# A change to a kernel

A Trainium2 kernel in Tile for eight cores. Each change is traced through the code before it is run; then its result is given, and at the end why.

## The inputs

From the reference program:

~~~python
D_MODEL = 1024
BATCH = 1
SEQ = 512
DEPTH = 2
N_MIXERS = 2
N_RET = (DEPTH + 1) // 2
N_FOX = DEPTH // 2
D_PLE = 256
D_FF = 2816
EPS = 1e-6
RET_DK = 256
RET_HEADS = D_MODEL // RET_DK
RET_DV = 2 * RET_DK
RET_CHUNK = 128
ROPE_BASE = 10000.0
RET_IN = RET_HEADS * (2 * RET_DK + 2 * RET_DV)
FOX_DH = 64
FOX_HEADS = D_MODEL // FOX_DH
FOX_BLOCK = 128
FOX_IN = 3 * FOX_HEADS * FOX_DH + FOX_HEADS
kernel_name = "hybrid_retention_forgetting_attention_macaron"
_drawn_inputs = setup_float32
def setup_float32(seed: int = 0) -> dict:
    key = jax.random.key(0)
    ks = jax.random.split(key, 14)
    f32 = jnp.float32
    nrm = lambda k, shape, fan: jax.random.normal(k, shape, f32) * (fan ** -0.5)
    return {
        "x": jax.random.normal(ks[0], (BATCH, SEQ, D_MODEL), f32),
        "p": jax.random.normal(ks[1], (DEPTH, BATCH, SEQ, D_PLE), f32),
        "norm_w": 1.0 + 0.02 * jax.random.normal(ks[2], (DEPTH, 4, D_MODEL), f32),
        "ffn_w_in": nrm(ks[3], (DEPTH, 2, D_MODEL, 2 * D_FF), D_MODEL),
        "ffn_w_out": nrm(ks[4], (DEPTH, 2, D_FF, D_MODEL), D_FF),
        "ret_w_in": nrm(ks[5], (N_RET, D_MODEL, RET_IN), D_MODEL),
        "ret_gn_w": 1.0 + 0.02 * jax.random.normal(ks[6], (N_RET, RET_HEADS, RET_DV), f32),
        "ret_w_out": nrm(ks[7], (N_RET, RET_HEADS * RET_DV, D_MODEL), RET_HEADS * RET_DV),
        "fox_w_in": nrm(ks[8], (N_FOX, D_MODEL, FOX_IN), D_MODEL),
        "fox_b_f": jax.random.uniform(ks[9], (N_FOX, FOX_HEADS), f32, 1.0, 4.0),
        "fox_w_out": nrm(ks[10], (N_FOX, D_MODEL, D_MODEL), D_MODEL),
        "ple_w_proj": nrm(ks[11], (DEPTH, D_PLE, D_MODEL), D_PLE),
        "ple_w_gate": nrm(ks[12], (DEPTH, D_MODEL, D_MODEL), D_MODEL),
        "final_norm_w": 1.0 + 0.02 * jax.random.normal(ks[13], (D_MODEL,), f32),
    }
def setup_float32(seed=0):
    import zlib
    import numpy as np
    out = dict(_drawn_inputs(seed))
    spreads = {}
    factors = {}
    for name, (base, spread) in spreads.items():
        noise = np.random.default_rng([zlib.crc32(name.encode()), seed]).standard_normal(out[name].shape)
        drawn = base * np.exp(spread * noise) if base else spread * noise
        out[name] = __import__('jax').numpy.asarray(drawn.astype(out[name].dtype))
    for name, factor in factors.items():
        out[name] = (out[name] * factor).astype(out[name].dtype)
    return out
def setup_inputs():
    return {k: jnp.asarray(v).astype(jnp.bfloat16) for k, v in setup_float32(0).items()}
~~~

## The kernel

This version passes the check below. Parts that the changes do not touch are left out, as marked.

~~~python
import numpy as np
import ml_dtypes
import concourse.bass as bass
from concourse import mybir
F32 = mybir.dt.float32
BF = mybir.dt.bfloat16
I32 = mybir.dt.int32
AF = mybir.ActivationFunctionType
# ... lines 9 to 15 stand in the diff
MAGIC = 0x5F3759DF
ALL = ("core_a", "core_b", "hbm")
def input_shard_spec():
    return {
        "ffn_w_out": (None, None, ALL, None),
        "ret_gn_w": (None, ("core_a", "core_b"), "hbm"),
        "ret_w_out": (None, ALL, None),
        "fox_b_f": (None, ALL),
        "fox_w_out": (None, ALL, None),
    }
def _tables():
    t = {}
    half = 128
    inv = (10000.0 ** (-np.arange(half, dtype=np.float32) / np.float32(half))).astype(np.float32)
# ... lines 30 to 34 left out
    dec = np.where(x[None] >= 0, np.exp(lg[:, None, None] * np.maximum(x, 0)[None]), 0.0) / 16.0
    t["dec"] = np.repeat(dec, 2, axis=0).astype(np.float32)
    sel = np.zeros((8, 128, 8), np.float32)
    for c in range(8):
        sel[c, :, (c // 2) * 2:(c // 2) * 2 + 2] = 1.0
    t["sel"] = sel
    t["ident"] = np.eye(128, dtype=np.float32)
    t["tri"] = (np.arange(128)[:, None] <= np.arange(128)[None, :]).astype(np.float32)
    t["nmask"] = np.where(np.arange(128)[None, :] <= np.arange(128)[:, None], 0.0, -1e30).astype(np.float32)
    ep = np.zeros((128, 128), np.float32)
    rem = np.float32(EPS)
    for i in range(3):
        pc = rem.astype(ml_dtypes.bfloat16).astype(np.float32)
        ep[i] = pc
        rem = np.float32(rem - pc)
# ... lines 50 to 55 left out
def kernel(tc, ins, outs):
# ... lines 57 to 60 left out
    dr = {
        "cos": nc.inline_tensor(tb["cos"], name="t_cos"),
        "sin": nc.inline_tensor(tb["sin"], name="t_sin"),
        "dec": nc.inline_tensor(tb["dec"], name="t_dec"),
        "sel": nc.inline_tensor(tb["sel"], name="t_sel"),
        "identf": nc.inline_tensor(tb["ident"], name="t_identf"),
        "identb": nc.inline_tensor(tb["ident"].astype(bf16), name="t_identb"),
        "tri": nc.inline_tensor(tb["tri"], name="t_tri"),
        "nmask": nc.inline_tensor(tb["nmask"].astype(bf16), name="t_nmask"),
        "eps": nc.inline_tensor(tb["eps"].astype(bf16), name="t_eps"),
        "sel6": nc.inline_tensor(tb["sel6"].astype(bf16), name="t_sel6"),
    }
    import contextlib
    es = contextlib.ExitStack()
    with es:
# ... lines 76 to 93 stand in the diff
        W = {}
        MB = 1 << 20
        queue = []
        key = [None]
        def ld(out, in_, nbytes):
            queue.append((out, in_, nbytes, key[0]))
        def need(k):
            last = max((i for i, q in enumerate(queue) if q[3] == k), default=-1)
            for _ in range(last + 1):
                o, i, n, _k = queue.pop(0)
                S.dma_start(out=o, in_=i)
        def pump(budget=None, after=None):
            while queue and (budget is None or budget > 0):
                o, i, n, _k = queue.pop(0)
                ins_ = S.dma_start(out=o, in_=i)
                if after is not None:
                    tc.add_manual_dep(ins_.ins, after.ins.name, mybir.DependencyInfo(
# ... lines 111 to 117 stand in the diff
            kk = 8 // split
            for i in range(split):
                for h in range(2):
                    ld(wi[:, h, kk * i:kk * i + kk, :],
                       src[:, kk * i:kk * i + kk, bass.ds(pid * 352 + 2816 * h, 352)], 0.69 * MB / split)
            wo = wt([128, 3, 1024], BF, "wo", 2)
            ld(wo[:, 0:2, :], ins["ffn_w_out"][l, j, 0:256, :].rearrange("(k p) d -> p k d", p=128), 0.5 * MB)
# ... lines 125 to 136 stand in the diff
        sel = wt([128, 8], F32, "sel")
        identf = wt([128, 128], F32, "identf")
        epsb = wt([128, 128], BF, "epsb")
        tri = wt([128, 128], F32, "tri")
        nmask = wt([128, 128], BF, "nmask")
        sel6 = wt([6, 2, 128], BF, "sel6")
        ld(epsb[:], dr["eps"][:], 0)
        key[0] = "ret"
        wr = wt([128, 8, 4, 256], BF, "big", 3)
        rs = ins["ret_w_in"][0].rearrange("(k p) f -> p k f", p=128)
        hd = pid // 2
        for k2 in range(2):
            ks = slice(4 * k2, 4 * k2 + 4)
            ld(wr[:, ks, 0, :], rs[:, ks, bass.ds(hd * 256, 256)], 0.25 * MB)
            ld(wr[:, ks, 1, :], rs[:, ks, bass.ds(hd * 256 + 1024, 256)], 0.25 * MB)
            ld(wr[:, ks, 2, :], rs[:, ks, bass.ds(pid * 256 + 2048, 256)], 0.25 * MB)
            ld(wr[:, ks, 3, :], rs[:, ks, bass.ds(pid * 256 + 4096, 256)], 0.25 * MB)
        ld(cos[:], dr["cos"][:], 0.25 * MB)
        ld(sin[:], dr["sin"][:], 0.25 * MB)
        ld(dec[:], dr["dec"][bass.ds(pid, 1)].rearrange("o p f -> (o p) f"), 0.25 * MB)
        ld(sel[:], dr["sel"][bass.ds(pid, 1)].rearrange("o p f -> (o p) f"), 0)
        ld(identf[:], dr["identf"][:], 0.06 * MB)
        gnw = wt([128, 2], BF, "gnw")
        for i in range(2):
            ld(gnw[:, i:i + 1], ins["ret_gn_w"][0, 0, 128 * i:128 * i + 128].rearrange("(p o) -> p o", o=1), 0)
        wro = wt([128, 2, 1024], BF, "wro")
        ld(wro[:], ins["ret_w_out"][0].rearrange("(k p) d -> p k d", p=128), 0.5 * MB)
        pump()
        load_ffn(0, 1)
        def load_ple(l):
# ... lines 167 to 175 stand in the diff
                ld(wg[:, 2 * i:2 * i + 2, :], src[:, 2 * i:2 * i + 2, :], 0.5 * MB)
            W["wg", l] = wg
            W["wpj", l] = wpj
            W["po", l] = po
        load_ple(0)
        wf = wt([128, 8, 386], BF, "wf")
        wfo = wt([128, 1024], BF, "wfo")
        bfc = wt([128, 2], BF, "bfc")
        def load_fox():
            key[0] = "fox"
            fs = ins["fox_w_in"][0].rearrange("(k p) f -> p k f", p=128)
            for i in range(3):
                ld(wf[:, :, 128 * i:128 * i + 128], fs[:, :, bass.ds(pid * 128 + 1024 * i, 128)], 0.4 * MB)
            ld(wf[:, :, 384:386], fs[:, :, bass.ds(pid * 2 + 3072, 2)], 0.1 * MB)
            ld(wfo[:], ins["fox_w_out"][0], 0.25 * MB)
            ld(bfc[:], ins["fox_b_f"][0:1, :].to_broadcast([128, 2]), 0)
            ld(tri[:], dr["tri"][:], 0.06 * MB)
            ld(nmask[:], dr["nmask"][:], 0.03 * MB)
            ld(sel6[:], dr["sel6"][:], 0)
        onesb = wt([128, 128], BF, "onesb")
        V.memset(onesb[:], 1.0)
        onesk = wt([128, 128], BF, "onesk")
        V.memset(onesk[:], 1.0 / 1024)
        onesf = wt([128, 128], F32, "onesf")
        V.memset(onesf[:], 1.0)
        def psA():
            return pp.tile([128, 512], F32, name="psA", bufs=4)
        def psO():
# ... lines 204 to 209 stand in the diff
            V.tensor_scalar(y[:].bitcast(I32), x.bitcast(I32), -0.5, float(MAGIC), op0=OP.mult, op1=OP.add)
            for it in range(iters):
                V.tensor_tensor(a[:], y[:], y[:], op=OP.mult)
                V.scalar_tensor_tensor(a[:], a[:], -0.5, x, op0=OP.mult, op1=OP.mult)
                V.scalar_tensor_tensor(out_ap if it == iters - 1 else y[:], a[:], 1.5, y[:], op0=OP.add, op1=OP.mult)
        nwT = wt([128, 9, 8], F32, "nwT")
# ... lines 216 to 253 stand in the diff
            def mv(self, k):
                return self.t[:, k, :]
        class XG:
            def __init__(self, t):
# ... lines 258 to 285 stand in the diff
            V.tensor_tensor(xn[:], hw[:], r[:].unsqueeze(1).to_broadcast([128, 8, TL]), op=OP.mult)
# ... lines 287 to 345 stand in the diff
                for gu in range(2):
                    for k in range(8):
                        P.matmul(pg[0:mm, gu * T:gu * T + T], wi[:, gu, k, 128 * m:128 * m + mm], X_.mv(k),
                                 start=(k == 0), stop=(k == 7))
# ... lines 350 to 357 stand in the diff
                kts.append((lambda dt, m=m, mm=mm: wo[0:mm, m, 128 * dt:128 * dt + 128], hid[0:mm, m, :]))
            yield from out_proj(s, kts, 0.25)
        kT = wt([128, 2, 512], BF, "kT")
        vR = wt([128, 4, 256], BF, "vR")
        gnh = wt([128, 2], F32, "gnh")
        def ret(s):
# ... lines 364 to 373 stand in the diff
                    for k in range(8):
                        P.matmul(p1[:, hf * T:hf * T + T], wr[:, k, i, 128 * hf:128 * hf + 128], X_.mv(k),
# ... lines 376 to 460 stand in the diff
        lf = wt([128, 4, 2], F32, "lf")
        pcs = wt([6, 512], BF, "pcs")
        def fox(s):
# ... lines 464 to 471 stand in the diff
                for k in range(8):
                    P.matmul(pq[:, i * T:i * T + T], wf[:, k, 128 * i:128 * i + 128], X_.mv(k),
# ... lines 474 to 620 stand in the diff
            done.add((s, name))
            if all((q, name) in done for q in range(NS)):
                if name == "ffn00":
                    load_ffn(1, 0)
                    load_fox()
                elif name == "ret":
                    ple_proj(0)
                    load_ple(1)
                elif name == "ffn01":
                    load_ffn(1, 1)
# ... lines 631 to 641 stand in the diff
                yield from norm_ag(s, l * 4 + 1)
                yield from (ret if l == 0 else fox)(s)
                mark(s, "ret" if l == 0 else "fox")
                yield from norm_ag(s, l * 4 + 2)
                yield from ffn(s, l, 1)
                mark(s, f"ffn{l}1")
                yield from ple(s, l)
                mark(s, f"ple{l}")
                if l == 0:
                    yield from norm_ag(s, 4)
                else:
                    yield from final(s)
        gens = [stream(s) for s in range(NS)]
        ready = [0.0] * NS
        urgent = [False] * NS
        t, last = 0.0, 0
        live = set(range(NS))
# ... lines 659 to 669 left out
~~~

## The check

Each version is built for the chip and then run in the instruction-level simulator with its race detector on. The run must end, and the outputs must be finite and agree with the reference within bounds. A version can fail by a data race, a semaphore race, a deadlock, NaN or inf, wrong values, a read of memory that it has not written, or a refusal by the build. The simulator fills memory that was never written with NaN and refuses most reads of bytes that still belong to an earlier tile. Tile gives a tile its slot at its first write; tiles of one tag take their slots in the order in which the code first writes them, while other ready work may be reordered; a deadlock over slots is found when the kernel is built. The race detector takes semaphore waits and drains, with what follows from them, as order. Queue order serves between TensorE's matmuls and transposes, except in the row-tile case below; on another engine it does not order a compute instruction's write after an earlier compute instruction's read, whatever the distance. It also counts as data races, when nothing orders them, two engines on one PSUM bank and 32-partition quadrant, reads included; two matmuls from different row tiles of one tiling mode into one bank and quadrant; and two Pool instructions in which different Q7 cores both read or both write the same 16 partitions, the cores being counted from each operand's start partition. A wait on an engine's compute instruction covers its earlier compute instructions. Most reads of SBUF or PSUM bytes last written under another tensor's name are refused, padding included.

## Change 1, to the kernel above

~~~diff
--- before.py
+++ after.py
@@ -9,7 +9,7 @@
 OP = mybir.AluOpType
 AX = mybir.AxisListType
 G = [list(range(8))]
-NS = 2
+NS = 4
 T = 512 // NS
 TL = T // 8
 EPS = 1e-6
@@ -76,18 +76,21 @@
         wp = es.enter_context(tc.sbuf_pool(name="wp", bufs=1))
         ap = es.enter_context(tc.sbuf_pool(name="ap", bufs=2))
         pp = es.enter_context(tc.psum_pool(name="pp", bufs=1))
-        pid = nc.sync.partition_id()
         V, A, P, S = nc.vector, nc.scalar, nc.tensor, nc.sync
         ET = mybir.EngineType
         es.enter_context(tc.manual_schedule(engines={ET.PE, ET.Activation, ET.DVE, ET.Pool, ET.SP}))
         def wt(shape, dt, name, bufs=1):
             return wp.tile(shape, dt, name=name, bufs=bufs)
         xt = wt([128, 4, 1024], BF, "big", 3)
-        xo = ap.tile([TL, NS, 1024], BF, name="xg0", bufs=1)
-        nw = ap.tile([9, 1024], BF, name="rota")
+        xo = wt([NS * TL, 1024], BF, "xo")
+        nw = wt([9, 1024], BF, "nw")
         identb = wt([128, 128], BF, "identb")
-        for t in range(2):
-            A.dma_start(out=xt[:, t, :], in_=ins["x"][0, 128 * t:128 * t + 128, :])
+        for t in range(1):
+            S.dma_start(out=xt[:, t, :], in_=ins["x"][0, 128 * t:128 * t + 128, :])
+        pid = nc.sync.partition_id()
+        warm = wt([128, 1], F32, "warm")
+        V.memset(warm[:], 0.0)
+        A.activation(warm[:], warm[:], AF.Tanh)
         A.dma_start(out=identb[:], in_=dr["identb"][:])
         A.dma_start(out=nw[0:8, :], in_=ins["norm_w"].rearrange("l n d -> (l n) d"))
         A.dma_start(out=nw[8:9, :], in_=ins["final_norm_w"].rearrange("(o d) -> o d", o=1))
@@ -111,7 +114,7 @@
                         mybir.DependencyClass.Sync, mybir.DependencyReason.DATA), reason="load pacing")
                 if budget is not None:
                     budget -= n
-        def load_ffn(l, j, split=1):
+        def load_ffn(l, j, split=2):
             key[0] = ("ffn", l, j)
             wi = wt([128, 2, 8, 352], BF, "wi", 2)
             src = ins["ffn_w_in"][l, j].rearrange("(k p) f -> p k f", p=128)
@@ -125,12 +128,15 @@
             ld(wo[0:96, 2, :], ins["ffn_w_out"][l, j, 256:352, :], 0.19 * MB)
             W["wi", l, j] = wi
             W["wo", l, j] = wo
-        load_ffn(0, 0, split=2)
+        load_ffn(0, 0)
+        for t in range(1, 4):
+            queue.insert(3 + t, (xt[:, t, :], ins["x"][0, 128 * t:128 * t + 128, :], 0, None))
+        def own(dst, src):
+            S_ = src.rearrange("(s c i) d -> s c i d", s=NS, i=TL)
+            for s in range(NS):
+                ld(dst[s * TL:s * TL + TL, :], S_[s, bass.ds(pid, 1)].rearrange("o i d -> (o i) d"), 0)
+        own(xo, ins["x"][0])
         pump()
-        for t in range(2, 4):
-            ld(xt[:, t, :], ins["x"][0, 128 * t:128 * t + 128, :], 0)
-        for s in range(NS):
-            ld(xo[:, s, :], ins["x"][0, bass.ds(pid * TL + s * T, TL), :], 0)
         cos = wt([128, 512], F32, "cos")
         sin = wt([128, 512], F32, "sin")
         dec = wt([128, 512], F32, "dec")
@@ -167,9 +173,8 @@
             key[0] = ("ple", l)
             wpj = wt([128, 2, 1024], BF, "wpj")
             ld(wpj[:], ins["ple_w_proj"][l].rearrange("(k p) d -> p k d", p=128), 0.5 * MB)
-            po = wt([TL, NS, 256], BF, "po")
-            for s in range(NS):
-                ld(po[:, s, :], ins["p"][l, 0, bass.ds(pid * TL + s * T, TL), :], 0)
+            po = wt([NS * TL, 256], BF, "po")
+            own(po, ins["p"][l, 0])
             wg = wt([128, 8, 1024], BF, "big", 3)
             src = ins["ple_w_gate"][l].rearrange("(k p) d -> p k d", p=128)
             for i in range(4):
@@ -204,6 +209,8 @@
             return pp.tile([128, 512], F32, name="psO", bufs=2)
         def psS():
             return pp.tile([128, 512], F32, name="psS", bufs=2)
+        def tick(inst):
+            pump(1, inst)
         def newton(out_ap, x, shape, tag, iters=2):
             y = ap.tile(shape, F32, name=f"ny{tag}")
             a = ap.tile(shape, F32, name=f"na{tag}")
@@ -216,38 +223,37 @@
         H = [wt([128, 8, TL], F32, f"h{s}") for s in range(NS)]
         ss0 = wt([128, 4], F32, "ss0")
         rst0 = wt([128, 4], F32, "rst0")
-        x0T = [ap.tile([128, 8, T], BF, name="xc") for s in range(NS)]
+        x0T = [ap.tile([128, 8, T], BF, name="xc", bufs=4) for s in range(NS)]
         def start_x(s):
-            nt = T // 128
-            for t in range(nt * s, nt * s + nt):
-                sqj = ap.tile([128, 1024], BF, name="rotb")
-                A.activation(sqj[:], xt[:, t, :], AF.Square, accum_out=ss0[:, t:t + 1])
+            sqj = ap.tile([128, 1024], BF, name="xa")
+            A.activation(sqj[:], xt[:, s, :], AF.Square, accum_out=ss0[:, s:s + 1])
             if s == 0:
                 pt = pp.tile([128, 8, 10], BF, name="psS", bufs=2)
                 for k in range(8):
                     P.transpose(pt[:, k, 0:9], nw[:, 128 * k:128 * k + 128], identb[0:9, 0:9])
                 V.tensor_copy(nwT[:], pt[:, :, 0:9].rearrange("p k n -> p n k"))
-            sl = slice(nt * s, nt * s + nt)
-            x = ap.tile([128, nt], F32, name="nx0")
+            sl = slice(s, s + 1)
+            x = ap.tile([128, 1], F32, name="nx0")
             V.tensor_scalar(x[:], ss0[:, sl], 1.0 / 1024, EPS, op0=OP.mult, op1=OP.add)
-            newton(rst0[:, sl], x[:], [128, nt], "t")
-            for t in range(nt * s, nt * s + nt):
-                xn = ap.tile([128, 1024], BF, name="rotb")
-                V.tensor_scalar(xn[:], xt[:, t, :], rst0[:, t:t + 1], None, op0=OP.mult)
-                px = pp.tile([128, 8, 128], BF, name="psA", bufs=4)
-                for k in range(8):
-                    P.transpose(px[:, k, :], xn[:, 128 * k:128 * k + 128], identb[:])
-                tt = t - nt * s
-                V.tensor_tensor(x0T[s][:, 0:4, 128 * tt:128 * tt + 128], px[:, 0:4, :],
-                                nwT[:, 0, 0:4].unsqueeze(2).to_broadcast([128, 4, 128]), op=OP.mult)
-                for k in range(4, 8):
-                    A.activation(x0T[s][:, k, 128 * tt:128 * tt + 128], px[:, k, :], AF.Copy,
-                                 scale=nwT[:, 0, k:k + 1])
-        def start_h(s):
-            ph = pp.tile([128, 8, TL], BF, name="psS", bufs=2)
+            newton(rst0[:, sl], x[:], [128, 1], "t")
+            xn = ap.tile([128, 1024], BF, name="xa")
+            V.tensor_scalar(xn[:], xt[:, s, :], rst0[:, sl], None, op0=OP.mult)
+            if s > 0:
+                yield 0.0, 3.0, True
+            px = pp.tile([128, 8, 128], BF, name="psA", bufs=4)
             for k in range(8):
-                P.transpose(ph[:, k, :], xo[:, s, 128 * k:128 * k + 128], identb[0:TL, 0:TL])
-            V.tensor_copy(H[s][:], ph[:])
+                P.transpose(px[:, k, :], xn[:, 128 * k:128 * k + 128], identb[:])
+            V.tensor_tensor(x0T[s][:, 0:4, :], px[:, 0:4, :],
+                            nwT[:, 0, 0:4].unsqueeze(2).to_broadcast([128, 4, 128]), op=OP.mult)
+            for k in range(4, 8):
+                A.activation(x0T[s][:, k, :], px[:, k, :], AF.Copy, scale=nwT[:, 0, k:k + 1])
+            yield 0.6, 0.8, False
+        def start_h():
+            ph = pp.tile([128, 8, NS * TL], BF, name="psS", bufs=2)
+            for k in range(8):
+                P.transpose(ph[:, k, :], xo[:, 128 * k:128 * k + 128], identb[0:NS * TL, 0:NS * TL])
+            for s in range(NS):
+                V.tensor_copy(H[s][:], ph[:, :, s * TL:s * TL + TL])
         class X0:
             def __init__(self, s):
                 self.t = x0T[s]
@@ -258,28 +264,23 @@
                 self.t = t
             def mv(self, k):
                 return self.t[:, :, k, :]
-            def flat(self, s):
-                c = ap.tile([128, 8, T], BF, name="xc")
-                V.tensor_copy(c[:].rearrange("p k (r t) -> p k r t", t=TL), self.t[:].rearrange("p r k t -> p k r t"))
+            def flat(self):
+                c = ap.tile([128, 8, T], BF, name="xc", bufs=4)
+                A.copy(c[:].rearrange("p k (r t) -> p k r t", t=TL), self.t[:].rearrange("p r k t -> p k r t"))
                 self.c = c
-            def st(self, k, t):
-                return self.c[:, k, 128 * t:128 * t + 128]
+            def st(self, k):
+                return self.c[:, k, :]
         X = [X0(s) for s in range(NS)]
-        SQ = {}
-        def norm_a(s, idx):
+        def norm(s, idx):
             h = H[s]
-            if s not in SQ:
-                sq = ap.tile([128, 2, 4 * TL], BF, name=f"sq{s}")
-                A.activation(sq[:].rearrange("p b f -> p (b f)"), h[:].rearrange("p k t -> p (k t)"), AF.Square)
-                SQ[s] = sq
+            sq = ap.tile([128, 8, TL], BF, name=f"sq{s}")
+            A.activation(sq[:], h[:], AF.Square)
             hw = ap.tile([128, 8, TL], F32, name=f"hw{s}")
             V.tensor_tensor(hw[:], h[:], nwT[:, idx, :].unsqueeze(2).to_broadcast([128, 8, TL]), op=OP.mult)
-            return SQ.pop(s), hw
-        def norm_b(s, sq, hw):
             ps = psS()
             P.matmul(ps[:, 0:TL], epsb[:], onesb[:, 0:TL], start=True, stop=False)
             for k in range(8):
-                P.matmul(ps[:, 0:TL], onesk[:], sq[:, k // 4, (k % 4) * TL:(k % 4 + 1) * TL], start=False, stop=(k == 7))
+                P.matmul(ps[:, 0:TL], onesk[:], sq[:, k, :], start=False, stop=(k == 7))
             r = ap.tile([128, TL], F32, name=f"rstd{s}")
             newton(r[:], ps[:, 0:TL], [128, TL], f"s{s}")
             xn = ap.tile([128, 8, TL], BF, name=f"xn{s}")
@@ -287,59 +288,48 @@
             return xn
         def norm_ag(s, idx):
             xg = ap.tile([128, 8, 8, TL], BF, name=f"xg{s}", bufs=1)
-            with tc.collective(replica_groups=G, shared_outs=[xg[:]], sems=1, stream=f"s{s}0") as cc:
-                sq, hw = norm_a(s, idx)
-                xn = norm_b(s, sq, hw)
+            with tc.collective(replica_groups=G, shared_outs=[xg[:]], sems=1, stream=f"s{s}") as cc:
+                xn = norm(s, idx)
                 (r,) = cc.sems
                 inc = cc.remote_dma_broadcast_einops(
                     xg[:].rearrange("p r k t -> p r (k t)"), xn[:].rearrange("p k t -> p (k t)"),
                     remote_sem=r, repeat="R p f -> S p R f")
                 cc.wait_inc(r, inc, acquire=[xg[:]])
             X[s] = XG(xg)
-            yield 0.3, 6.0, False
+            yield 0.3, 5.0, False
         def out_proj(s, kts, scale):
             nk = len(kts)
-            red = ap.tile([128, 2, 4, TL], BF, name=f"red{s}")
-            sq = ap.tile([128, 2, 4 * TL], BF, name=f"sq{s}")
-            for b in range(2):
-                part = ap.tile([128, 8, 4, TL], BF, name=f"part{s}{b}", bufs=1)
-                pss = [psO(), psO()]
-                for j0, j1 in ((0, max(1, nk - 1)), (max(1, nk - 1), nk)):
-                    for q in range(2):
-                        for i in range(2):
-                            for j in range(j0, j1):
-                                w, m = kts[j]
-                                P.matmul(pss[q][:, i * T:i * T + T], w(4 * b + 2 * q + i), m,
-                                         start=(j == 0 and i == 0), stop=(j == nk - 1), skip_group_check=True)
+            red = ap.tile([128, 8, TL], BF, name=f"red{s}")
+            part = ap.tile([128, 8, 8, TL], BF, name=f"part{s}", bufs=1)
+            pss = [psO(), psO()]
+            for j0, j1 in ((0, max(1, nk - 1)), (max(1, nk - 1), nk)):
                 for q in range(2):
-                    dst = part[:, :, 2 * q:2 * q + 2, :].rearrange("p r k t -> p k r t")
-                    src = pss[q][:].rearrange("p (k r t) -> p k r t", k=2, t=TL)
-                    if q == 0:
-                        A.activation(dst, src, AF.Copy, scale=scale)
-                    else:
-                        V.tensor_scalar(dst, src, scale, None, op0=OP.mult)
-                with tc.collective(replica_groups=G, shared_outs=[red[:, b]], shared_ins=[part[:]], sems=1,
-                                   stream=f"s{s}{b}") as cc:
-                    (r,) = cc.sems
-                    inc = cc.remote_dma_broadcast_einops(
-                        red[:, b].rearrange("p k t -> p (k t)"), part[:].rearrange("p r k t -> p r (k t)"),
-                        remote_sem=r, reduce="R p S f -> S p f", op=OP.add)
-                    cc.wait_inc(r, inc, acquire=[red[:, b]], acquire_for_writing=[part[:]])
-                if b == 0:
-                    yield 4 * nk * 0.131, 0.0, False
+                    for i in range(4):
+                        for j in range(j0, j1):
+                            w, m = kts[j]
+                            P.matmul(pss[q][:, i * T:i * T + T], w(4 * q + i), m,
+                                     start=(j == 0 and i == 0), stop=(j == nk - 1), skip_group_check=True)
+            for q in range(2):
+                dst = part[:, :, 4 * q:4 * q + 4, :].rearrange("p r k t -> p k r t")
+                sv = pss[q][:].rearrange("p (k r t) -> p k r t", k=4, t=TL)
+                if q == 0:
+                    A.activation(dst, sv, AF.Copy, scale=scale)
                 else:
-                    yield 4 * nk * 0.131, 4.2, True
-            for b in range(2):
-                hb = H[s][:, 4 * b:4 * b + 4, :]
-                add = V.tensor_tensor(hb, hb, red[:, b], op=OP.add)
-                A.activation(sq[:, b], hb, AF.Square)
-            pump(1.0 * MB, add)
-            SQ[s] = sq
+                    ev = V.tensor_scalar(dst, sv, scale, None, op0=OP.mult)
+            with tc.collective(replica_groups=G, shared_outs=[red[:]], shared_ins=[part[:]], sems=1, stream=f"s{s}") as cc:
+                (r,) = cc.sems
+                inc = cc.remote_dma_broadcast_einops(
+                    red[:].rearrange("p k t -> p (k t)"), part[:].rearrange("p r k t -> p r (k t)"),
+                    remote_sem=r, reduce="R p S f -> S p f", op=OP.add)
+                cc.wait_inc(r, inc, acquire=[red[:]], acquire_for_writing=[part[:]])
+            tick(ev)
+            yield 8 * nk * 0.066, 4.8, True
+            V.tensor_tensor(H[s][:], H[s][:], red[:], op=OP.add)
         def ffn(s, l, j):
             X_ = X[s]
             need(("ffn", l, j))
             wi, wo = W["wi", l, j], W["wo", l, j]
-            hid = ap.tile([128, 3, T], BF, name=f"hid{s}")
+            hid = ap.tile([128, 3, T], BF, name="hid")
             for m in range(3):
                 mm = 128 if m < 2 else 96
                 pg = psA()
@@ -350,8 +340,10 @@
                 th = ap.tile([128, T], F32, name="th")
                 A.activation(th[0:mm, :], pg[0:mm, 0:T], AF.Tanh, scale=0.5)
                 V.scalar_tensor_tensor(th[0:mm, :], th[0:mm, :], 1.0, pg[0:mm, 0:T], op0=OP.add, op1=OP.mult)
-                V.tensor_tensor(hid[0:mm, m, :], th[0:mm, :], pg[0:mm, T:2 * T], op=OP.mult)
-                yield 2.1, 0.0, False
+                ev = V.tensor_tensor(hid[0:mm, m, :], th[0:mm, :], pg[0:mm, T:2 * T], op=OP.mult)
+                if m == 0:
+                    tick(ev)
+                yield 1.05, 0.0, False
             kts = []
             for m in range(3):
                 mm = 128 if m < 2 else 96
@@ -364,10 +356,10 @@
             need("ret")
             X_ = X[s]
             c0 = s * T
-            nt = T // 128
             qT = ap.tile([128, 2, T], BF, name="qT")
             if s == 0:
                 V.tensor_scalar(gnh[:], gnw[:], 0.5, None, op0=OP.mult)
+            X_.flat()
             def rot(i, dst):
                 p1 = psA()
                 for hf in range(2):
@@ -376,85 +368,74 @@
                                  start=(k == 0), stop=(k == 7))
                 a = ap.tile([128, 2, T], F32, name="rota")
                 b = ap.tile([128, 2, T], F32, name="rotb")
-                pv = p1[:].rearrange("p (h t) -> p h t", t=T)
+                pv = p1[:, 0:2 * T].rearrange("p (h t) -> p h t", t=T)
                 V.tensor_tensor(a[:], pv, cos[:, c0:c0 + T].unsqueeze(1).to_broadcast([128, 2, T]), op=OP.mult)
                 V.tensor_tensor(b[:], pv, sin[:, c0:c0 + T].unsqueeze(1).to_broadcast([128, 2, T]), op=OP.mult)
-                nc.gpsimd.tensor_tensor(dst[0], a[:, 0, :], b[:, 1, :], op=OP.subtract)
-                nc.gpsimd.tensor_tensor(dst[1], a[:, 1, :], b[:, 0, :], op=OP.add)
+                V.tensor_tensor(dst[0], a[:, 0, :], b[:, 1, :], op=OP.subtract)
+                V.tensor_tensor(dst[1], a[:, 1, :], b[:, 0, :], op=OP.add)
             rot(0, [qT[:, 0, :], qT[:, 1, :]])
-            X_.flat(s)
-            yield 2.1, 0.0, False
+            yield 1.05, 0.0, False
             rot(1, [kT[:, 0, c0:c0 + T], kT[:, 1, c0:c0 + T]])
-            yield 2.1, 0.0, False
-            for t in range(nt):
-                pv = psO()
-                for k in range(8):
-                    P.matmul(pv[:, 0:256], X_.st(k, t), wr[:, k, 2, :], start=(k == 0), stop=(k == 7))
-                A.copy(vR[:, nt * s + t, :], pv[:, 0:256])
-            yield 2.1, 0.0, False
-            gs = ap.tile([128, 2, T], F32, name="gs")
+            yield 1.05, 0.0, False
+            pv = psA()
+            for k in range(8):
+                P.matmul(pv[:, 0:256], X_.st(k), wr[:, k, 2, :], start=(k == 0), stop=(k == 7))
+            A.copy(vR[:, s, :], pv[:, 0:256])
+            yield 1.05, 0.0, False
+            gs = ap.tile([128, 2, T], F32, name="gs", bufs=4)
             pg = psA()
             for m in range(2):
                 for k in range(8):
                     P.matmul(pg[:, m * T:m * T + T], wr[:, k, 3, 128 * m:128 * m + 128], X_.mv(k),
                              start=(k == 0), stop=(k == 7))
-            pgv = pg[:].rearrange("p (h t) -> p h t", t=T)
-            nk = nt * (s + 1)
-            sT = ap.tile([128, 4, T], BF, name="sT")
-            def score(kt):
-                lo = max(0, 128 * kt - c0)
-                ps = psA()
+            pgv = pg[:, 0:2 * T].rearrange("p (h t) -> p h t", t=T)
+            A.activation(gs[:], pgv, AF.Tanh, scale=0.5)
+            ps = psA()
+            for j in range(s + 1):
+                kt = s - j
                 for hf in range(2):
-                    P.matmul(ps[:, lo:T], kT[:, hf, 128 * kt:128 * kt + 128], qT[:, hf, lo:T],
+                    P.matmul(ps[:, j * T:j * T + T], kT[:, hf, 128 * kt:128 * kt + 128], qT[:, hf, :],
                              start=(hf == 0), stop=(hf == 1))
-                x0 = c0 + lo - 128 * kt
-                V.tensor_tensor(sT[:, kt, lo:T], ps[:, lo:T], dec[:, x0:x0 + T - lo], op=OP.mult)
-            for kt in range(nk):
-                score(kt)
-            A.activation(gs[:], pgv, AF.Tanh, scale=0.5)
+            sT = ap.tile([128, 4 * T], BF, name="sT")
+            ev = V.tensor_tensor(sT[:, 0:T * (s + 1)], ps[:, 0:T * (s + 1)], dec[:, 0:T * (s + 1)], op=OP.mult)
+            tick(ev)
             V.scalar_tensor_tensor(gs[:], gs[:], 1.0, pgv, op0=OP.add, op1=OP.mult)
-            yield 2.1 + 0.25 * nk, 0.5, False
-            ssl = ap.tile([128, nt], F32, name=f"ssl{s}")
-            ssa = ap.tile([128, 8, nt], F32, name=f"ssa{s}")
-            po = psO()
-            pov = po[:].rearrange("p (h t) -> p h t", t=T)
+            yield 1.05 + 0.13 * (s + 1), 0.8, False
+            ssl = ap.tile([128, 1], F32, name=f"ssl{s}")
+            ssa = ap.tile([128, 8, 1], F32, name=f"ssa{s}")
+            po = psA()
+            pov = po[:, 0:2 * T].rearrange("p (h t) -> p h t", t=T)
             sq = ap.tile([128, 2, T], BF, name="sqo")
-            for kt in range(nk):
-                lo = max(0, 128 * kt - c0)
-                for m in range(2):
-                    P.matmul(po[:, m * T + lo:m * T + T], vR[:, kt, 128 * m:128 * m + 128], sT[:, kt, lo:T],
-                             start=(kt == 0 and m == 0), stop=(kt == nk - 1), skip_group_check=True)
+            for m in range(2):
+                for j in range(s + 1):
+                    P.matmul(po[:, m * T:m * T + T], vR[:, s - j, 128 * m:128 * m + 128], sT[:, j * T:j * T + T],
+                             start=(j == 0), stop=(j == s))
             A.activation(sq[:], pov, AF.Square)
             for m in range(2):
                 V.scalar_tensor_tensor(gs[:, m, :], pov[:, m, :], gnh[:, m:m + 1], gs[:, m, :], op0=OP.mult, op1=OP.mult)
-            yield 0.25 * nk, 0.8, True
+            yield 0.13 * (s + 1), 0.7, True
             with tc.collective(replica_groups=G, shared_outs=[ssa[:]], sems=1, stream=f"s{s}") as cc:
                 pss = psS()
-                for t in range(nt):
-                    for m in range(2):
-                        P.matmul(pss[:, t:t + 1], sq[:, m, 128 * t:128 * t + 128], onesb[:, 0:1],
-                                 start=(m == 0), stop=(m == 1))
-                V.tensor_copy(ssl[:], pss[:, 0:nt])
+                for m in range(2):
+                    P.matmul(pss[:, 0:1], sq[:, m, :], onesb[:, 0:1], start=(m == 0), stop=(m == 1))
+                V.tensor_copy(ssl[:], pss[:, 0:1])
                 (r,) = cc.sems
                 inc = cc.remote_dma_broadcast_einops(ssa[:], ssl[:], remote_sem=r, repeat="R p f -> S p R f")
                 cc.wait_inc(r, inc, acquire=[ssa[:]])
-            yield 0.1, 3.0, True
-            sm = ap.tile([128, nt, 8], F32, name="ssm")
-            V.tensor_tensor(sm[:].rearrange("p t r -> p r t"), ssa[:], sel[:].unsqueeze(2).to_broadcast([128, 8, nt]), op=OP.mult)
-            sp = ap.tile([128, nt], F32, name="ssp")
+            yield 0.1, 3.2, True
+            sm = ap.tile([128, 8], F32, name="ssm")
+            V.tensor_tensor(sm[:], ssa[:].rearrange("p r o -> p (r o)"), sel[:], op=OP.mult)
+            sp = ap.tile([128, 1], F32, name="ssp")
             V.tensor_reduce(sp[:], sm[:], axis=AX.X, op=OP.add)
             V.tensor_scalar(sp[:], sp[:], 1.0 / 512, EPS, op0=OP.mult, op1=OP.add)
-            rr = ap.tile([128, nt], F32, name="rrr")
-            newton(rr[:], sp[:], [128, nt], "r")
+            rr = ap.tile([128, 1], F32, name="rrr")
+            newton(rr[:], sp[:], [128, 1], "r")
             yield 0.0, 2.3, True
             pb = psS()
-            for t in range(nt):
-                P.matmul(pb[:, 128 * t:128 * t + 128], rr[:, t:t + 1].to_broadcast([128, 128]), identf[:],
-                         start=True, stop=True)
+            P.matmul(pb[:, 0:128], rr[:, 0:1].to_broadcast([128, 128]), identf[:], start=True, stop=True)
             y = ap.tile([128, 2, T], BF, name="yT")
-            for m in range(2):
-                V.tensor_tensor(y[:, m, :], gs[:, m, :], pb[:, 0:T], op=OP.mult)
-            yield 0.6, 0.7, False
+            V.tensor_tensor(y[:], gs[:], pb[:, 0:T].unsqueeze(1).to_broadcast([128, 2, T]), op=OP.mult)
+            yield 0.3, 0.6, True
             yield from out_proj(s, [(lambda dt, m=m: wro[:, m, 128 * dt:128 * dt + 128], y[:, m, :]) for m in range(2)], 1.0)
         fkT = wt([128, 512], BF, "fkT")
         fv = wt([128, 4, 128], BF, "fv")
@@ -464,8 +445,8 @@
             need("fox")
             X_ = X[s]
             c0 = s * T
-            nt = T // 128
-            X_.flat(s)
+            n = T * (s + 1)
+            X_.flat()
             qT = ap.tile([128, T], BF, name="fqT")
             pq = psA()
             for i in range(2):
@@ -474,147 +455,131 @@
                              start=(k == 0), stop=(k == 7))
             V.tensor_copy(qT[:], pq[:, 0:T])
             A.activation(fkT[:, c0:c0 + T], pq[:, T:2 * T], AF.Copy, scale=0.125)
-            yield 2.1, 0.0, False
-            z = ap.tile([128, nt, 2], F32, name="fz")
-            for t in range(nt):
-                pv = psO()
-                for k in range(8):
-                    P.matmul(pv[:, 0:130], X_.st(k, t), wf[:, k, 256:386], start=(k == 0), stop=(k == 7))
-                V.tensor_tensor(z[:, t, :], pv[:, 128:130], bfc[:], op=OP.add)
-                V.tensor_copy(fv[:, nt * s + t, :], pv[:, 0:128])
-            e = ap.tile([128, nt, 2], F32, name="fe")
+            yield 1.05, 0.0, False
+            z = ap.tile([128, 2], F32, name="fz")
+            pv = psA()
+            for k in range(8):
+                P.matmul(pv[:, 0:130], X_.st(k), wf[:, k, 256:386], start=(k == 0), stop=(k == 7))
+            V.tensor_tensor(z[:], pv[:, 128:130], bfc[:], op=OP.add)
+            V.tensor_copy(fv[:, s, :], pv[:, 0:128])
+            e = ap.tile([128, 2], F32, name="fe")
             V.scalar_tensor_tensor(e[:], z[:], -1.0, z[:], op0=OP.mult, op1=OP.min)
             A.activation(e[:], e[:], AF.Exp)
-            A.activation(e[:], e[:], AF.Ln, bias=1.0)
-            ls = lf[:, nt * s:nt * s + nt, :]
-            V.scalar_tensor_tensor(ls, z[:], 0.0, e[:], op0=OP.min, op1=OP.subtract)
-            yield 1.1, 4.0, True
+            yl = ap.tile([128, 2], F32, name="fyl")
+            ex = ap.tile([128, 2], F32, name="fex")
+            V.tensor_scalar(yl[:], e[:], -0.307, 1.0, op0=OP.mult, op1=OP.add)
+            V.tensor_tensor(yl[:], yl[:], e[:], op=OP.mult)
+            for it in range(2):
+                A.activation(ex[:], yl[:], AF.Exp, scale=-1.0)
+                V.scalar_tensor_tensor(ex[:], e[:], 1.0, ex[:], op0=OP.add, op1=OP.mult)
+                V.scalar_tensor_tensor(yl[:], ex[:], -1.0, yl[:], op0=OP.add, op1=OP.add)
+            V.scalar_tensor_tensor(lf[:, s, :], z[:], 0.0, yl[:], op0=OP.min, op1=OP.subtract)
+            yield 0.53, 4.0, True
             pc = psS()
-            for t in range(nt):
-                g = nt * s + t
-                for j in range(g + 1):
-                    P.matmul(pc[:, 2 * t:2 * t + 2], tri[:] if j == g else onesf[:], lf[:, j, :],
-                             start=(j == 0), stop=(j == g))
-            pt3 = ap.tile([128, nt, 2, 3], BF, name="pt3")
-            rem = ap.tile([128, nt, 2], F32, name="frem")
-            pcv = pc[:, 0:2 * nt].rearrange("p (t h) -> p t h", h=2)
-            V.tensor_scalar(rem[:], pcv, -1.0, None, op0=OP.mult)
+            for j in range(s + 1):
+                P.matmul(pc[:, 0:2], tri[:] if j == s else onesf[:], lf[:, j, :], start=(j == 0), stop=(j == s))
+            pt3 = ap.tile([128, 2, 3], BF, name="pt3")
+            rem = ap.tile([128, 2], F32, name="frem")
+            V.tensor_scalar(rem[:], pc[:, 0:2], -1.0, None, op0=OP.mult)
             for i in range(3):
-                V.tensor_copy(pt3[:, :, :, i], rem[:])
+                V.tensor_copy(pt3[:, :, i], rem[:])
                 if i < 2:
-                    V.tensor_tensor(rem[:], rem[:], pt3[:, :, :, i], op=OP.subtract)
+                    V.tensor_tensor(rem[:], rem[:], pt3[:, :, i], op=OP.subtract)
             yield 0.3, 1.7, True
             pr = pp.tile([6, T], BF, name="psS", bufs=2)
-            for t in range(nt):
-                P.transpose(pr[:, 128 * t:128 * t + 128], pt3[:, t, :, :].rearrange("p h i -> p (h i)"), identb[:])
+            P.transpose(pr[:], pt3[:].rearrange("p h i -> p (h i)"), identb[:])
             V.tensor_copy(pcs[:, c0:c0 + T], pr[:])
-            yield 0.2, 0.6, True
-            pes = {}
-            units = [(t, h) for t in range(nt) for h in range(2)]
-            def qk(t, h):
-                n = 128 * (nt * s + t + 1)
+            yield 0.1, 0.6, False
+            pes = []
+            for h in range(2):
                 hs = slice(64 * h, 64 * h + 64)
                 ps = psA()
-                P.matmul(ps[:, 0:n], qT[hs, 128 * t:128 * t + 128], fkT[hs, 0:n], start=True, stop=False)
+                P.matmul(ps[:, 0:n], qT[hs, :], fkT[hs, 0:n], start=True, stop=False)
                 P.matmul(ps[:, 0:n], sel6[:, h, :], pcs[:, 0:n], start=False, stop=False)
                 P.matmul(ps[:, n - 128:n], identb[:], nmask[:], start=False, stop=True)
-                mx = ap.tile([128, 1], F32, name=f"fmx{s}")
+                mx = ap.tile([128, 1], F32, name="fmx")
                 V.tensor_reduce(mx[:], ps[:, 0:n], axis=AX.X, op=OP.max, negate=True)
-                pe = ap.tile([128, 512], BF, name=f"fpe{s}", bufs=4)
-                sm = ap.tile([128, 1], F32, name=f"fsm{s}", bufs=4)
+                pe = ap.tile([128, 512], BF, name="fpe", bufs=4)
+                sm = ap.tile([128, 1], F32, name="fsm", bufs=4)
                 A.activation(pe[:, 0:n], ps[:, 0:n], AF.Exp, bias=mx[:], accum_out=sm[:])
-                pes[t, h] = (pe, sm)
-            def nrm(t, h):
-                n = 128 * (nt * s + t + 1)
-                pe, sm = pes[t, h]
+                pes.append((pe, sm))
+            yield 0.3 + 0.27 * (s + 1), 1.5, False
+            for pe, sm in pes:
                 V.reciprocal(sm[:], sm[:])
                 V.tensor_scalar(pe[:, 0:n], pe[:, 0:n], sm[:], None, op0=OP.mult)
-            def av(t, h):
-                qt = nt * s + t
+            pts = []
+            for h, (pe, sm) in enumerate(pes):
+                pT = pp.tile([128, 4, 128], BF, name="psA", bufs=4)
+                for j in range(s + 1):
+                    P.transpose(pT[:, j, :], pe[:, 128 * j:128 * j + 128], identb[:])
+                pTs = ap.tile([128, 4, 128], BF, name="fpT")
+                if h == 0:
+                    A.copy(pTs[:, 0:s + 1, :], pT[:, 0:s + 1, :])
+                else:
+                    ev = V.tensor_copy(pTs[:, 0:s + 1, :], pT[:, 0:s + 1, :])
+                    tick(ev)
+                pts.append(pTs)
+            yield 0.13 * (s + 1), 0.6, False
+            oT = ap.tile([128, T], BF, name="foT")
+            po = psA()
+            for h in range(2):
                 hs = slice(64 * h, 64 * h + 64)
-                pe, sm = pes[t, h]
-                pT = pp.tile([128, 4, 128], BF, name="psA", bufs=4)
-                for j in range(qt + 1):
-                    P.transpose(pT[:, j, :], pe[:, 128 * j:128 * j + 128], identb[:])
-                pTs = ap.tile([128, 4, 128], BF, name=f"fpT{s}")
-                if h == 0:
-                    A.copy(pTs[:, 0:qt + 1, :], pT[:, 0:qt + 1, :])
-                else:
-                    V.tensor_copy(pTs[:, 0:qt + 1, :], pT[:, 0:qt + 1, :])
-                return pTs
-            oT = ap.tile([128, T], BF, name="foT")
-            def av2(t, pts):
-                qt = nt * s + t
-                po = psS()
-                for h in range(2):
-                    hs = slice(64 * h, 64 * h + 64)
-                    for j in range(qt + 1):
-                        P.matmul(po[hs, 0:128], fv[:, j, hs], pts[h][:, j, :], start=(j == 0), stop=(j == qt))
-                V.tensor_copy(oT[:, 128 * t:128 * t + 128], po[:, 0:128])
-            for h in range(2):
-                qk(0, h)
-            yield 0.7, 0.0, True
-            for h in range(2):
-                qk(1, h)
-            for h in range(2):
-                nrm(0, h)
-            yield 0.7, 1.0, True
-            pts = [av(0, h) for h in range(2)]
-            for h in range(2):
-                nrm(1, h)
-            yield 0.4, 0.5, True
-            av2(0, pts)
-            pts = [av(1, h) for h in range(2)]
-            yield 0.6, 0.5, True
-            av2(1, pts)
-            yield 0.3, 0.5, False
+                for j in range(s + 1):
+                    P.matmul(po[hs, 0:128], fv[:, j, hs], pts[h][:, j, :], start=(j == 0), stop=(j == s))
+            V.tensor_copy(oT[:], po[:, 0:128])
+            yield 0.13 * (s + 1), 0.5, False
             yield from out_proj(s, [(lambda dt: wfo[:, 128 * dt:128 * dt + 128], oT[:])], 1.0)
         proj = {}
+        NT = NS * TL
         def ple_proj(l):
             need(("ple", l))
-            pj = wt([128, 8, NS, TL], F32, "pj")
-            pT = ap.tile([128, 2, NS, TL], BF, name="pTs")
-            ps = pp.tile([128, 2, NS, TL], BF, name="psS", bufs=2)
-            for s in range(NS):
-                for k in range(2):
-                    P.transpose(ps[:, k, s, :], W["po", l][:, s, 128 * k:128 * k + 128], identb[0:TL, 0:TL])
+            pj = wt([128, 8, NT], F32, "pj")
+            pT = ap.tile([128, 2, NT], BF, name="pTs")
+            ps = pp.tile([128, 2, NT], BF, name="psS", bufs=2)
+            for k in range(2):
+                P.transpose(ps[:, k, :], W["po", l][:, 128 * k:128 * k + 128], identb[0:NT, 0:NT])
             V.tensor_copy(pT[:], ps[:])
             pm = psS()
             for m in range(8):
                 for k in range(2):
-                    P.matmul(pm[:, m * NS * TL:(m + 1) * NS * TL], W["wpj", l][:, k, 128 * m:128 * m + 128],
-                             pT[:, k, :, :], start=(k == 0), stop=(k == 1))
-            V.tensor_scalar(pj[:].rearrange("p m s t -> p (m s t)"), pm[:, 0:8 * NS * TL], 0.5, None, op0=OP.mult)
+                    P.matmul(pm[:, m * NT:(m + 1) * NT], W["wpj", l][:, k, 128 * m:128 * m + 128],
+                             pT[:, k, :], start=(k == 0), stop=(k == 1))
+            V.tensor_scalar(pj[:].rearrange("p m t -> p (m t)"), pm[:, 0:8 * NT], 0.5, None, op0=OP.mult)
             proj[l] = pj
         def ple(s, l):
-            sq, hw = norm_a(s, l * 4 + 3)
-            xn = norm_b(s, sq, hw)
-            yield 0.3, 2.4, True
+            xn = norm(s, l * 4 + 3)
+            yield 0.3, 2.9, True
             pg = psS()
             for m in range(8):
                 for k in range(8):
                     P.matmul(pg[:, m * TL:m * TL + TL], W["wg", l][:, k, 128 * m:128 * m + 128], xn[:, k, :],
                              start=(k == 0), stop=(k == 7))
-            th = ap.tile([128, 8, TL], F32, name=f"pth{s}")
+            th = ap.tile([128, 8, TL], F32, name="pth")
             A.activation(th[:], pg[:, 0:8 * TL].rearrange("p (m t) -> p m t", t=TL), AF.Tanh, scale=0.5)
-            V.scalar_tensor_tensor(th[:], th[:], 1.0, proj[l][:, :, s, :], op0=OP.add, op1=OP.mult)
+            V.scalar_tensor_tensor(th[:], th[:], 1.0, proj[l][:, :, s * TL:s * TL + TL], op0=OP.add, op1=OP.mult)
             V.tensor_tensor(H[s][:], H[s][:], th[:], op=OP.add)
-            yield 1.8, 1.2, True
+            yield 1.8, 0.8, True
         def final(s):
-            sq, hw = norm_a(s, 8)
-            fa = wt([TL, 8, 1024], BF, "big", 3)
-            with tc.collective(replica_groups=G, shared_outs=[fa[:]], sems=1, stream=f"s{s}") as cc:
-                xn = norm_b(s, sq, hw)
-                pf = pp.tile([TL, 1024], BF, name="psS", bufs=2)
-                for k in range(8):
-                    P.transpose(pf[:, 128 * k:128 * k + 128], xn[:, k, :], identb[:])
-                fo = ap.tile([TL, 1024], BF, name="rota")
-                V.tensor_copy(fo[:, 0:512], pf[:, 0:512])
-                A.copy(fo[:, 512:], pf[:, 512:])
-                (r,) = cc.sems
-                inc = cc.remote_dma_broadcast_einops(fa[:], fo[:], remote_sem=r, repeat="R p f -> S p R f")
-                cc.wait_inc(r, inc, acquire=[fa[:]])
-            S.dma_start(out=out[0, s * T:s * T + T, :].rearrange("(r p) d -> p r d", p=TL), in_=fa[:])
+            yield from norm_ag(s, 8)
+            fo = ap.tile([128, 1024], BF, name="xa")
+            c = ap.tile([128, 8, T], BF, name="xc", bufs=4)
+            for b in range(2):
+                ks = slice(4 * b, 4 * b + 4)
+                cv = c[:, ks, :].rearrange("p k (r t) -> p k r t", t=TL)
+                xv = X[s].t[:, :, ks, :].rearrange("p r k t -> p k r t")
+                if b == 0:
+                    V.tensor_copy(cv, xv)
+                else:
+                    A.copy(cv, xv)
+            for b in range(2):
+                pf = pp.tile([128, 512], BF, name="psA", bufs=4)
+                for k in range(4):
+                    P.transpose(pf[:, 128 * k:128 * k + 128], c[:, 4 * b + k, :], identb[:])
+                if b == 0:
+                    A.copy(fo[:, 0:512], pf[:])
+                else:
+                    V.tensor_copy(fo[:, 512:1024], pf[:])
+                S.dma_start(out=out[0, s * T:s * T + T, 512 * b:512 * b + 512], in_=fo[:, 512 * b:512 * b + 512])
             yield 1.0, 0.0, False
         done = set()
         def mark(s, name):
@@ -631,11 +596,11 @@
                 elif name == "ple0":
                     ple_proj(1)
         def stream(s):
-            start_x(s)
-            yield 1.0, 0.0, False
+            if s > 0:
+                yield 0.0, 4.0 * s - 2.0, True
+            yield from start_x(s)
             if s == NS - 1:
-                for q in range(NS):
-                    start_h(q)
+                start_h()
             for l in range(2):
                 yield from ffn(s, l, 0)
                 mark(s, f"ffn{l}0")
~~~

### Trace

1. Diff, in order.
   - `NS = 4`, so `T = 128`, `TL = 16`.
   - `xo` becomes `wt([64,1024])` and `nw` its own wp tile. `xt[:,0]` loads on SP, and `warm` is a Tanh preload.
   - `load_ffn` defaults to `split=2`. `xt` 1..3 are inserted in the queue, and `own` fills `xo` and `po`.
   - `tick` pumps one load behind a V instruction.
   - `start_x` becomes a generator; `start_h()` takes no argument and writes all four `H`. `xc` gets 4 slots and `xa` is a new tag.
   - `norm` merges norm_a and norm_b. `out_proj` uses one `part`/`red` per stream and two psO banks. `hid` loses its per-stream name.
   - `ret`, `fox`, `ple` and `final` are rewritten for T=128.
   - `stream(s)` gains a start delay of `4.0 * s - 2.0`, and `start_h()` is called by stream 3 only.

2. Queue indices. `load_ffn(0,0)` queues four `wi` pieces at 0..3 and two `wo` pieces. `queue.insert(3 + t, ...)` for t=1,2,3 uses 4, 5, 6, so the `xt` pieces sit between `wi` and `wo`. The first `pump()` has no budget and issues everything, `xo` included. Closed.

3. `own`. For s=0..3, rows `16s:16s+16` of `dst` come from `S_[s, pid]`, that is tokens 128s+16·pid+i. All 64 rows of `xo` are written by DMA under the name `xo`. `po` gets the same under key `("ple", l)`, which `need` drains. Closed.

4. `out_proj` flags. For nk=3 the passes are j in {0,1}, then {2}. In each psO bank only i=0, j=0 has `start`; the i=1..3, j=0 matmuls find cleared bits and overwrite, since the Trainium skill's PSUM page says a first_mm clears the bits over the whole bank. Columns are disjoint: 4×128=512. For nk=1 the second pass is empty and `stop` falls at j=0. Closed.

5. Scores and table. For s=3, j=0..3 fills `ps[:, 128j:128j+128]` with kt=3-j; the old `x0 = c0 + lo - 128*kt` equals 128j, so `dec[:, 0:512]` matches. `sT` is read at the same columns, with `vR[:, s-j]`. For s=0 only 128 columns are read, all written. Closed.

6. PSUM shapes. `ph` is 8×64 bf16 = 1024 bytes, `px` 2048, `pm` 8×64 fp32 = 2048, `pf` 1024. psA 4 + psO 2 + psS 2 = 8 banks. All fit.

7. `big` has 3 slots for `xt`, `wr`, `wg0`, then `wg1` over `xt`. `load_ple(1)` is queued after every stream marks "ret", so all readers of `xt` precede it. `final` no longer uses the tag. Closed.

8. Who writes `H[s]` before its first read? The only initial writer is `V.tensor_copy(H[s][:], ph[...])` in `start_h`, reached under `if s == NS - 1` after `yield from start_x(s)`. The first reader is `V.tensor_tensor(H[s][:], H[s][:], red[:], op=OP.add)` at the end of `out_proj`. For stream 0 that read belongs to another generator, so emission order decides.

9. Emission times, reading each yield as (work, latency, urgent), which `ready`, `urgent` and `t, last = 0.0, 0` suggest; the loop's body is left out.
   - Stream 0 ends `start_x` at 0.6 and is ready at 1.4.
   - Its three ffn steps cost 1.05 each. With stream 1's zero-work step between them, they end near 4.55.
   - `yield 8 * nk * 0.066, 4.8, True` with nk=3 is 1.58 of work, to 6.13. The stream is then ready at about 10.9, and urgent.

10. Stream 3 on the same clock. Its first yield has latency 4·3-2=10. It resumes at 10 or later and emits the Square, newton and `xn` part, then yields 3.0, to at least 13. It then emits the px transposes and yields 0.6, 0.8. Only after that does `start_h()` run, so at 14.4 or later. Stream 0's add is due at about 11, urgent, and over 3 units earlier.

11. Can other work hold stream 0 back that long? Streams 1 and 2 take chunks of 0.6, 1.05 or 1.58. Stream 1's third ffn chunk may push the add to about 11.3, or an out_proj chunk to about 12.5. Stream 3's last step before `start_h` is not urgent, so load delays it too. By this reckoning stream 0 resumes first.

12. Could a plain round robin save it? `start_h` would fall on stream 3's fourth resume and the add on stream 0's sixth, which is safe. But the yields carry times and the loop keeps a clock, so that reading fits the printed variables poorly.

13. Does a dependency repair the order? Tile tracks accesses in the order the code emits them. A read emitted before `start_h` has no earlier write to wait for; `start_h` later becomes a write after it. `H` is a wp tile with one slot and one name per stream, so nothing else fills those bytes. The add reads unwritten memory, and the same resume goes on to `norm_ag`, which squares `H[0]`.

14. Remaining places.
   - `xc`: each stream holds at most one live tile, with 4 slots. Closed.
   - `hid` with 2 slots for 4 streams: three streams interleaved inside ffn could block V at the third's first write. This turns on the left-out loop and stays only possible.
   - `final` covers all of `c` and `fo` before they are read. Closed.
   - `tick(ev)` points at V work emitted earlier. Closed.

15. Weighing. The met-first fault is stream 0's residual add on `H[0]`, emitted before the sole initial write in `start_h`; the slot pressure on `hid` is only possible. The forecast is a read of memory that was never written, with NaN as the neighbouring form. The unseen scheduler body leaves some room for a pass.

Verdict before the run: it reads memory that it has not written, or goes out of bounds (chance of passing: 27 in 100).

### Result

The version read memory that it had not written, or went out of bounds.

~~~text
concourse.bass_interp.WorkerFailure: Worker process crashed during simulation: 1 (exit code 1), 2 (exit code 1), 3 (exit code 1), 4 (exit code 1), 5 (exit code 1), 6 (exit code 1), 7 (exit code 1), 8 (exit code 1)
Worker 1 raised RuntimeError: Attempt to read data for sbuf tensor h0_177 (id: 37) accessed memory that's uninitialized
(The other workers' errors are in this exception's `raised`, and on stderr.)
~~~

## Trying a fix

Step 13 found it: `h0_177` in the message is `H[0]`, whose sole initial writer, `start_h()`, is emitted by stream 3, likely after stream 0's residual add. Calling it in stream 0, which starts without delay, puts all four writes ahead of every read.

~~~diff
--- before.py
+++ after.py
@@ -600,5 +600,5 @@
                 yield 0.0, 4.0 * s - 2.0, True
             yield from start_x(s)
-            if s == NS - 1:
+            if s == 0:
                 start_h()
             for l in range(2):
~~~

Stream 0 now writes all four `H` tiles before its own `ffn`, and the other streams' adds are likely far later. `identb` and `xo` are already issued, so TensorE only waits for their loads. Yields and other emission order stay, and the failing version had already passed the slot check of the build. `ph` takes one psS slot earlier and frees it at once. A race or wrong value in the rewritten parts, hidden so far, is the remaining risk. Chance of passing: 80 in 100.

The patched version passed the check.

The run confirms that with `if s == 0:` the check passes; the patched version was not run on a chip. The patch cures the fault. The try calls the other streams' adds only "likely far later": that order rests on the left-out loop, and it is the passing run that shows that no add read its `H` tile before the copies were emitted. TensorE is not the only engine that waits for `xo`: the `V.tensor_copy` writes to `H` read `ph`, so they wait for it too, ahead of stream 0's ffn work. Nor is the psS slot freed at once: `ph` holds it until the four copies have read it.

## Why change 1 failed

The deciding rule comes from Tile's tracking of accesses in the order in which the code emits them: a read emitted before the first write has nothing to wait for. In the kernel before change 1 the condition `s == NS - 1` also stood, but with two streams and no start delay the last one reached it early.

A chip would be harmed: by the code the add uses whatever the bytes held, and the later copy overwrites `H[0]`, losing the ffn output that the add put there.

The trace in hindsight. Steps 8 to 11 and 13 decided it. The result settles the emission order that steps 9 to 12 inferred from yield values, with the scheduler loop left out; step 12's round-robin alternative is ruled out.

Step 1's note that `tick` pumps one load is inexact: a load queued with 0 bytes leaves the budget of 1 unspent, so one `tick` can issue several. The possible block over `hid` in step 14 did not occur at build here; the patched version has the same `hid` lines and passed.

To carry over. When start-up staggering or the stream count changes, recompute when the one stream that initializes shared state runs, against the first reader in every other stream, since Tile orders only accesses in emitted order.
